# A change to a kernel

A Trainium2 kernel in raw Bass. Each change is traced through the code before it is run; then its result is given, and at the end why.

## The inputs

From the reference program:

~~~python
D_MODEL = 1024
BATCH = 1
SEQ = 256
DEPTH = 2
DEC_BATCH = 8
DEC_SEQ = 1
PAST_LEN = 1024
PAGE_SIZE = 128
N_EVEN = (DEPTH + 1) // 2
N_ODD = DEPTH // 2
MIX_WIDTH = D_MODEL
CONV_CH = MIX_WIDTH // 2
CONV_GROUPS = 8
CONV_W = 3
SGU_CH = MIX_WIDTH // 2
SGU_GROUPS = 4
SGU_GROUP_CH = SGU_CH // SGU_GROUPS
CHUNK = 128
N_HEADS = 16
HEAD_DIM = MIX_WIDTH // N_HEADS
N_KV_HEADS = 4
GROUP = N_HEADS // N_KV_HEADS
ROPE_DIM = HEAD_DIM // 4
ROPE_THETA = 500000.0
IDX_HEADS = 8
IDX_DIM = 64
IDX_ROPE_DIM = IDX_DIM // 4
TOPK_MAX = 256
Q_BLOCK = 64
D_FF = 256 * ((8 * D_MODEL // 3 + 255) // 256)
N_EXPERTS = 8
TOP_K = 2
D_EXPERT = D_MODEL
ALPHA = (2 * DEPTH) ** 0.25
BETA = (8 * DEPTH) ** -0.25
LN_EPS = 1e-5
EVEN_IN = 3 * CONV_CH + 2 * SGU_CH
EVEN_SPLITS = [CONV_CH, 2 * CONV_CH, 3 * CONV_CH, 3 * CONV_CH + SGU_CH]
Q_END = N_HEADS * HEAD_DIM
K_END = Q_END + N_KV_HEADS * HEAD_DIM
V_END = K_END + N_KV_HEADS * HEAD_DIM
QI_END = V_END + IDX_HEADS * IDX_DIM
~~~

The reference program's inputs, by name, type and shape:

~~~text
x_prompt: float32 [1, 256, 1024]
x_sample: float32 [8, 1, 1024]
cache_k: float32 [1, 80, 128, 4, 64]
cache_v: float32 [1, 80, 128, 4, 64]
cache_kidx: float32 [1, 80, 128, 64]
state_conv: float32 [1, 8, 2, 512]
page_table: int32 [8, 8]
ln1_g: float32 [2, 1024]
ln1_b: float32 [2, 1024]
ln2_g: float32 [2, 1024]
ln2_b: float32 [2, 1024]
w_in_even: float32 [1, 1024, 2560]
conv_w: float32 [1, 3, 512]
sgu_ln_g: float32 [1, 512]
sgu_ln_b: float32 [1, 512]
sgu_w: float32 [1, 4, 128, 128]
sgu_b: float32 [1, 4, 128]
w_out_even: float32 [1, 1024, 1024]
ffn_w1: float32 [1, 1024, 2816]
ffn_w3: float32 [1, 1024, 2816]
ffn_w2: float32 [1, 2816, 1024]
w_in_odd: float32 [1, 1024, 2120]
w_out_odd: float32 [1, 1024, 1024]
router_w: float32 [1, 1024, 8]
router_b: float32 [1, 8]
moe_w1: float32 [1, 8, 1024, 1024]
moe_w3: float32 [1, 8, 1024, 1024]
moe_w2: float32 [1, 8, 1024, 1024]
~~~

## The kernel

This version passes the check below. Parts that the changes do not touch are left out, as marked.

~~~python
from contextlib import ExitStack
import numpy as np
import concourse.bass as bass
from concourse import mybir
F32 = mybir.dt.float32
I32 = mybir.dt.int32
U32 = mybir.dt.uint32
ALU = mybir.AluOpType
ACT = mybir.ActivationFunctionType
AX = mybir.AxisListType.X
P = 128
D = 1024
KD = D // P
TP, TS = 256, 8
T = TP + TS
CH = 512
FF = 2816
KF = FF // P
NE = 8
CAP = 104
# ... lines 21 to 28 left out
ALPHA = 4.0 ** 0.25
# ... lines 30 to 33 left out
NB = 4
V_LN1G, V_LN1B, V_LN2G, V_LN2B, V_SG, V_SB, V_CW, NVEC = 0, 16, 32, 48, 64, 68, 72, 84
QI, KI, KK, VV, QQ = 0, 4, 5, 7, 9
ROPED = [QI, QI + 1, QI + 2, QI + 3, KI, KK, KK + 1] + [QQ + c for c in range(KD)]
class Count:
    def __init__(self, sem):
        self.sem, self.base, self.k, self.phase = sem, 0, 0, 0
    def inc(self, ins, by=1):
        ins.then_inc(self.sem, by)
        self.k += by
        return self.base + self.k
    def enter(self, i, per):
        self.start, self.per = self.base + self.k, per
        self.base, self.k, self.phase = self.start + i * per, 0, self.start
    def leave(self, n):
        assert self.k == self.per, (self.k, self.per)
        self.base, self.k = 0, self.start + n * self.per
        self.phase = 0
def build(nc, x_prompt, x_sample, cache_k, cache_v, cache_kidx, state_conv, page_table,
# ... lines 53 to 57 left out
    with ctx:
        ctx.enter_context(nc.allow_non_contiguous_dma(reason="small tables and packed vectors"))
        def sb(name, shape, dt=F32):
            return ctx.enter_context(nc.sbuf_tensor(name, shape, dt))
# ... lines 62 to 69 stand in the diff
        scr = sb("scr", [P, 6144])
        cache = sb("cache", [P, 2048])
# ... lines 72 to 74 left out
        ones = sb("ones", [P, P])
        one8 = sb("one8", [8, P])
        vecraw = cache[0:NVEC, 0:P]
        vec = sb("vec", [P, NVEC])
        mean = sb("mean", [P, T])
        var = sb("var", [P, T])
        rstd = sb("rstd", [P, T])
        silu = sb("silu", [P, 2, T])
# ... lines 83 to 88 left out
        wrb = sb("wrb", [1, NE])
        ktv = sb("ktv", [P, 2, 512])
# ... lines 91 to 97 stand in the diff
        key = sb("key", [P, 4], I32)
        sst = sb("sst", [P, 8])
        lgr = sb("lgr", [P, 3, 8])
# ... lines 101 to 106 stand in the diff
        tg = sb("tg", [P, 3, 8, 2])
# ... lines 108 to 123 left out
        before = square[:, 3, :]
        all1 = square[:, 4, :]
        ps = [ctx.enter_context(nc.psum_tensor(f"ps{i}", [P, 512], F32)) for i in range(8)]
# ... lines 127 to 143 left out
        S = [scr[:, 2048 + 1024 * i:3072 + 1024 * i].rearrange("p (u h s) -> p u h s", u=2, h=2) for i in range(2)]
# ... lines 145 to 147 left out
        kiw = cache[:, 0:KD * 136].rearrange("p (k n) -> p k n", k=KD)
# ... lines 149 to 153 left out
        SS = slot[1][:, 0:1032]
        PTs = slot[1][:, 1032:2184].rearrange("p (r q) -> p r q", r=9)
        om = [slot[1][:, 2184 + 256 * i:2440 + 256 * i] for i in range(2)]
# ... lines 157 to 177 stand in the diff
        silug = silu[:].rearrange("p a t -> p (a t)")[:, 0:2 * CAP].rearrange("p (a s) -> p a s", a=2)
        def slab(s, k, n):
            return slot[s][:, 0:k * n].rearrange("p (k n) -> p k n", k=k)
        consts_in, x_in, even_in, idx_in = sem("consts_in"), sem("x_in"), sem("even_in"), sem("idx_in")
        slab_in = [sem(f"slab_in{s}") for s in range(NSLOT)]
        pool_consts, causal_w = sem("pool_consts"), sem("causal_w")
        group_done = sem("group_done")
        group_free = sem("group_free")
# ... lines 186 to 191 stand in the diff
        z_done, z_t, z_copied = sem("z_done"), sem("z_t"), sem("z_copied")
# ... lines 193 to 217 left out
        zeros_ready, rows_cleared = sem("zeros_ready"), sem("rows_cleared")
# ... lines 219 to 223 left out
        S_EIN, S_EOUT, S_UP, S_UPLAST = (0, 1, 2, 3, 4), (5, 0), (1, 2, 3, 4, 5), 0
# ... lines 225 to 227 left out
        G_MIX = G_EIN + 20
        G_EOUT = G_MIX + 4
        G_UP = G_EOUT + KD
        G_DOWN = G_UP + 2 * KF
        G_OIN = G_DOWN + KD
# ... lines 233 to 237 left out
        def up_views(s):
            v = slot[s][:, :].rearrange("p (w k n) -> p w k n", w=2, k=KD)
            return v[:, 0], v[:, 1]
        @block.sync
        def _(sp):
# ... lines 243 to 289 left out
            for c in range(2):
                slot_free(S_OIN[3 + c], G_OIN + 14 + 4 * c)
                v = slab(S_OIN[3 + c], KD, 512)
                for i in range(4):
                    for a in range(2):
                        src = 512 * c + 256 * a + 64 * i
# ... lines 296 to 300 left out
            for c, s in enumerate(S_OOUT):
                slot_free(s, G_OOUT + 4 * (c + 1))
                for half in range(2):
                    v = slab(s, KD, 512)[64 * half:64 * half + 64]
                    for j in range(2):
                        src = w_out_odd[0, 512 * j + 256 * half:512 * j + 256 * half + 256, 512 * c:512 * c + 512]
                        load(s, v[:, 4 * j:4 * j + 4, :], src.rearrange("(i d) n -> d i n", d=64))
            def load_expert(s, e):
                if s < 4:
                    for v, w in zip(up_views(s), (moe_w1[0], moe_w3[0])):
                        src = w[bass.ds(e, 1), :, 256 * s:256 * s + 256]
                        load(s, v, src.rearrange("e (k p) n -> p (e k) n", p=P))
                else:
                    src = moe_w2[0][bass.ds(e, 1), :, 512 * (s - 4):512 * (s - 4) + 512]
# ... lines 315 to 335 left out
            with sp.Fori(1, n) as i:
                for s in range(NSLOT):
                    sp.wait_ge(group_done, G_MOE + (i - 1) * G_EXP + (2 * (s + 1) if s < 4 else KD + 2 + s - 3))
# ... lines 339 to 348 left out
        def _(pool):
            pool.memset(ones[:], 1.0 / D).then_inc(pool_consts, 1)
            pool.memset(one8[:], 1.0).then_inc(pool_consts, 1)
            pool.iota(iota8[:], pattern=[[1, 8]], base=0, channel_multiplier=0,
                      allow_small_or_imprecise_dtypes=True).then_inc(pool_consts, 1)
            pool.iota(iotac[:], pattern=[[1, ROUNDS * CAP]], base=1, channel_multiplier=0,
                      allow_small_or_imprecise_dtypes=True).then_inc(pool_consts, 1)
            for t in range(3):
                pool.iota(tg[:, t, :, 0], pattern=[[0, 8]], base=P * t, channel_multiplier=1,
                          allow_small_or_imprecise_dtypes=True).then_inc(pool_consts, 1)
            pool.memset(eps[:], EPS).then_inc(pool_consts, 1)
            n = 0
            for dst, src in ((vecraw[0:16], ln1_g.rearrange("l (c p) -> (l c) p", p=P)),
                             (vecraw[16:32], ln1_b.rearrange("l (c p) -> (l c) p", p=P)),
                             (vecraw[32:48], ln2_g.rearrange("l (c p) -> (l c) p", p=P)),
# ... lines 364 to 372 left out
                pool.dma_start(dst, src).then_inc(even_in, 16)
# ... lines 374 to 380 left out
            for pg in range(NPG):
                src = page_table[:, pg:pg + 1].rearrange("b a -> a b").to_broadcast([16, TS])
                pool.dma_start(idx[16 * pg:16 * pg + 16, 0, :], src).then_inc(idx_in, 16)
            pool.dma_start(digit[:], c_digit[:, :]).then_inc(idx_in, 16)
            pool.wait_ge(even_in, 16 * 12)
            pool.affine_select(out=wsr, in_=wsr, pattern=[[0, 4], [-1, P]], compare_op=ALU.is_ge, fill=0.0,
                               base=0, channel_multiplier=1).then_inc(causal_w, 1)
# ... lines 388 to 393 left out
            def gather_k(n, j):
                pool.indirect_dma_start(out=kraw[n % 2][j], out_offset=None, in_=krows,
                                        in_offset=off(1 + n // 2, 2 * j + n % 2)).then_inc(k_in[n % 2][j], 16)
            def gather_v(b):
# ... lines 398 to 404 stand in the diff
                pool.tensor_tensor((mean, rstd)[q % 2][:], hT[:, n, :], rope[:, 0, :], ALU.mult).then_inc(cosd, 1)
            pool.wait_ge(group_free, G_EOUT)
# ... lines 407 to 413 stand in the diff
                cosine(q, q)
# ... lines 415 to 454 left out
            with pool.Fori(0, n) as i:
                pool.wait_ge(group_done, G_MOE + (i - 1) * G_EXP + KD + 2)
                gather_x(i + 2)
                pool.wait_ge(group_free, G_MOE + (i + 1) * G_EXP)
                pool.dma_start(r_rows[bass.ds(i * CAP, CAP), :], orow).then_inc(rows_stored, 16)
# ... lines 460 to 469 left out
        def _(pe):
            done = Count(group_done)
            loads = [Count(s) for s in slab_in]
            got = [0]
            def arrived(s, by=16):
                loads[s].k += by
                pe.wait_ge(slab_in[s], loads[s].base + loads[s].k)
            def bank():
                g = done.base + done.k
# ... lines 479 to 487 stand in the diff
                done.inc(mm)
            def stats(c, n, src, sq, ready):
                if c == 0 and got[0]:
                    pe.wait_ge(var_done, got[0])
                pe.wait_ge(*ready)
                squares[0] += 1
                pe.wait_ge(sq_done, squares[0])
                pe.matmul(ps[4][:, 0:T], ones[:], src[:, c, :], start=(c == 0), stop=(c == n - 1))
                mm = pe.matmul(ps[5][:, 0:T], ones[:], sq[:, c, :], start=(c == 0), stop=(c == n - 1))
                if c == n - 1:
# ... lines 498 to 503 stand in the diff
                    for j in range(4):
                        c = 4 * n + j
                        group(lambda k: slab(s, KD, 512)[:, k, P * j:P * j + P], rhs, KD)
                        if c:
                            stats(c - 1, KD, rT, sqT, (group_free, g0 + c))
                stats(KD - 1, KD, rT, sqT, (group_free, g0 + KD))
# ... lines 510 to 518 left out
            pe.wait_ge(group_free, KD)
            for n, s in enumerate(S_EIN):
                arrived(s)
                for j in range(4):
                    group(lambda k: slab(s, KD, 512)[:, k, P * j:P * j + P], x, KD)
                if n == 1:
                    pe.wait_ge(even_in, 16 * 12)
                    pe.wait_ge(causal_w, 1)
                    pe.wait_ge(pool_consts, 8)
                    pe.transpose(ps[6][:, 0:NVEC], vecraw, square[0:NVEC, 0, 0:NVEC])
                    for c in range(4):
                        mm = pe.transpose(ps[6][:, 128 + 16 * c:144 + 16 * c], str_[:, P * c:P * c + P], square[0:16, 0, 0:16])
                    mm.then_inc(even_t, 1)
# ... lines 532 to 536 left out
                if n == 3:
                    pe.wait_ge(x_ready, 4)
# ... lines 539 to 554 left out
            for c in range(4):
# ... lines 556 to 576 stand in the diff
                    for s in pr:
                        arrived(s)
                    for j in range(2):
                        c = 4 * i + 2 * pair + j
# ... lines 581 to 588 stand in the diff
                            pe.wait_ge(ki_copied, c - 1)
# ... lines 590 to 608 stand in the diff
            def dots(u):
                t, c0 = u // 2, 2 * (u % 2)
                L = P * (t + 1)
                for half in range(2):
                    if u == 0:
                        pe.wait_ge(x_copied, 3)
                    else:
                        pe.wait_ge(rel_done, 2 * (u - 1) + half + 1)
                    for c in range(2):
                        mm = pe.matmul(ps[5 + half][:, 256 * c:256 * c + L],
                                       hT[64 * half:64 * half + 64, QI + c0 + c, P * t:P * t + P],
                                       hT[64 * half:64 * half + 64, KI, 0:L], start=True, stop=True)
# ... lines 621 to 635 stand in the diff
            pe.wait_ge(wrow_done, 1)
            pe.matmul(ps[7][:, 64:192], pick[:], wrow, start=True, stop=True)
# ... lines 638 to 645 stand in the diff
            pe.wait_ge(roped, 5)
# ... lines 647 to 650 left out
            for half in range(2):
                for j in range(4):
# ... lines 653 to 662 stand in the diff
                    pe.matmul(ps[5 + e][:, :], wm[:, 2 * half + e, :], relB[:, 512 * half:512 * half + 512],
                              start=(half == 0), stop=(half == 1))
            for half in range(2):
# ... lines 666 to 682 stand in the diff
                    pe.wait_ge(roped, 7)
                    pe.wait_ge(group_free, G_OIN + 10)
# ... lines 685 to 689 left out
                if i == 5:
# ... lines 691 to 695 left out
                    pe.transpose(ps[6][0:8, 128:192], hT[0:64, KI, TP:T], square[0:64, 0, 0:64]).then_inc(tok_t, 1)
# ... lines 697 to 716 left out
            def logits(u):
                t, c0 = u // 4, 2 * (u % 4)
                L = P * (t + 1)
# ... lines 720 to 881 left out
            with pe.Fori(0, n) as i:
# ... lines 883 to 897 left out
                pe.wait_ge(group_free, done.base + KD)
# ... lines 899 to 909 left out
        def _(act):
            norms, cen = [0], [0]
            def squares(n, src, ready):
                for c in range(n):
                    act.wait_ge(ready[0], ready[1] + c + 1)
                    act.activation(sqT[:, c, :], src[:, c, :], ACT.Square).then_inc(sq_done, 1)
# ... lines 916 to 922 stand in the diff
                for c in range(n):
                    cen[0] += 1
# ... lines 925 to 955 stand in the diff
            def relus(u):
                L = P * (u // 2 + 1)
                for half in range(2):
                    v = 2 * u + half
                    act.wait_ge(dots_done, v + 1)
                    if v >= 2:
# ... lines 962 to 994 stand in the diff
                        act.copy(ktv[:, t, :], ps[5 + t][:, :]).then_inc(tok_copied, 1)
                if i == 5:
                    act.wait_ge(tok_t, 2)
                    act.copy(kvs[:], ps[5][0:8, :]).then_inc(tok_copied, 1)
                    act.copy(kit[:, 0:2, :], ps[6][:, 0:128].rearrange("p (t d) -> p t d", t=2)).then_inc(tok_copied, 1)
                    act.copy(kit[0:8, 2, :], ps[6][0:8, 128:192]).then_inc(tok_copied, 1)
            def k_copy(n, jj, j):
# ... lines 1002 to 1005 left out
                act.copy(KT[n % 2][:, j, jj, :], ps[i % 2][:, :]).then_inc(k_copied, 1)
            def exps(u, half):
                L = P * (u // 4 + 1)
                act.wait_ge(lg_read, 2 * u + half + 1)
                for c in range(2):
                    col = 4 * (u % 2) + 2 * half + c
                    row_ = S[u % 2][:, half, c, 0:L]
                    ins = act.activation(row_, row_, ACT.Exp, bias=stat[:, col:col + 1], scale=0.125,
                                         accum_out=stat[:, 8 + col:9 + col])
                ins.then_inc(exp_done, 1)
# ... lines 1016 to 1077 left out
            act.wait_ge(rows_cleared, 16)
            n = act.value_load(npass[0:1, 0:1], min_val=NE, max_val=ROUNDS * NE)
            with act.Fori(0, n) as i:
                for m in range(KD):
                    act.wait_ge(group_done, G_MOE + i * G_EXP + m + 1)
                    act.wait_ge(group_free, G_MOE + i * G_EXP + m - 1)
                    act.activation(silug[:, m % 2, :], ps[(G_MOE + m) % NB][:, 0:CAP], ACT.Silu).then_inc(silu_done, 1)
            for t in range(3):
                m = P if t < 2 else 8
                act.wait_ge(fvar, t + 1)
                act.activation(fin[0:m, t, 14:15], fin[0:m, t, 13:14], ACT.Sqrt, bias=eps[0:m, 0:1]).then_inc(fstd, 1)
        @block.vector
        def _(dve):
            V = nc.vector
            chain = Count(dchain)
            free = Count(group_free)
            norms = [0]
            def mark(ins):
                return chain.inc(ins)
            def link(ins):
                dve.wait_ge(dchain, chain.inc(ins))
# ... lines 1099 to 1109 stand in the diff
                link(V.tensor_scalar(mean[:], ps[4][:, 0:T], scale, None, ALU.mult))
                link(V.tensor_tensor(var[:], mean[:], mean[:], ALU.mult))
                V.scalar_tensor_tensor(out=var[:], in0=ps[5][:, 0:T], scalar=scale, in1=var[:],
# ... lines 1113 to 1124 stand in the diff
            V.memset(tokg[:], 0.0)
            for c in range(KD):
                free.inc(V.tensor_copy(xT[:, c, :], filled()[:, 0:T]))
            dve.wait_ge(group_free, KD)
# ... lines 1129 to 1144 left out
            V.tensor_scalar(idx[:, 2, :], idxf[:], 2.0, 1.0, ALU.mult, ALU.add).then_inc(idx_done, 1)
# ... lines 1146 to 1167 left out
            for t in range(2):
                ins = V.tensor_copy(vtok[:, t, :], ps[6 + t][:, :])
            ins.then_inc(vt_copied, 1)
            for c in range(4):
                free.inc(V.tensor_tensor(yT[:, c, :], filled()[:, 0:T], hT[:, 8 + c, :], ALU.mult))
            dve.wait_ge(x_ready, 4)
            for g in range(4):
                b = filled()
                V.tensor_tensor(yT[:, 4 + g, 0:TP], b[:, 0:TP], hT[:, 12 + g, 0:TP], ALU.mult)
                link(V.tensor_scalar(css, hT[:, 16 + g, TP:T], w00[:, 0, g:g + 1], w00[:, 1, g:g + 1],
                                     ALU.mult, ALU.add))
                free.inc(V.tensor_tensor(yT[:, 4 + g, TP:T], css, hT[:, 12 + g, TP:T], ALU.mult))
                dve.wait_ge(group_free, free.k)
            dve.wait_ge(z_t, 1)
# ... lines 1182 to 1211 stand in the diff
                q = ropes[0]
                n = ROPED[q]
                dve.wait_ge(rot_done, q + 1)
                link(V.tensor_tensor(var[:], ps[4][:, 0:T], rope[:, 1, :], ALU.mult))
                dve.wait_ge(cosd, q + 1)
# ... lines 1217 to 1228 stand in the diff
            swp = ps[7][:, 0:32].rearrange("p (c b) -> p c b", c=4)
            V.tensor_copy(qv[lo, 0, 0], raw[lo])
            V.tensor_copy(qv[hi, 1, 1], raw[hi])
# ... lines 1232 to 1239 left out
            def weigh(u):
                t, c0 = u // 2, 2 * (u % 2)
                L = P * (t + 1)
                if u == 0:
                    dve.wait_ge(sc_clear, 2)
                for half in range(2):
                    v = 2 * u + half
                    dve.wait_ge(rel_done, v + 1)
                    for c in range(2):
                        wgt = wit[:, t, 2 * (c0 + c) + half:2 * (c0 + c) + half + 1]
                        ins = V.scalar_tensor_tensor(out=sc[:, t, 0:L], in0=rel[half][:, c, 0:L], scalar=wgt,
                                                     in1=sc[:, t, 0:L], op0=ALU.mult, op1=ALU.add)
                        if c == 0:
                            link(ins)
                    ins.then_inc(rel_used, 1)
                    dve.wait_ge(rel_used, v + 1)
            def select(t, rounds):
                L = P * (t + 1)
                dst = work[:, t, 0:L]
                for i in rounds:
                    src = dst if i else sc[:, t, 0:L]
                    link(V.max(out=mx8p[:], in_=src))
                    link(V.match_replace(out=dst, in_to_replace=mx8p[:], in_values=src, imm_value=TAKEN))
                if i == TOPK_P // 8 - 1:
                    link(V.scalar_tensor_tensor(out=dst, in0=dst, scalar=TAKEN / 2, in1=tri[:, 256 - L:256],
                                                op0=ALU.is_gt, op1=ALU.max))
# ... lines 1266 to 1271 left out
            def refine(s):
# ... lines 1273 to 1280 left out
                else:
                    V.tensor_scalar(ki, b, -1.0, float(1 << (28 - 4 * s)), ALU.add, ALU.mult).then_inc(key_read, 1)
# ... lines 1283 to 1285 left out
                    link(V.tensor_tensor(kt, kx, digit[:, s + 1:s + 2], ALU.bitwise_xor))
# ... lines 1287 to 1303 stand in the diff
            radix(7)
            link(V.memset(cache[:, 1088:1856], 0.0))
            for j in range(2):
                q = hT[:, QQ + 4 * j:QQ + 4 * j + 4, TP:T].rearrange("p x b -> p b x")
                for half, rows in ((0, lo), (1, hi)):
                    at = slice(16 + 8 * j + 4 * half, 20 + 8 * j + 4 * half)
                    ins = V.tensor_copy(qw[rows, j, :, at], q[rows])
            ins.then_inc(qw_done, 1)
            def masked_logits(u):
                t = u // 4
                L = P * (t + 1)
                if u >= 2:
                    dve.wait_ge(pt_done, 2 * (u - 1))
                for half in range(2):
                    dve.wait_ge(lg_done, 2 * u + half + 1)
                    dst = S[u % 2][:, half, :, 0:L]
# ... lines 1320 to 1327 left out
            def probs(u):
                L = P * (u // 4 + 1)
                for half in range(2):
# ... lines 1331 to 1333 left out
                    for c in range(2):
                        row_ = S[u % 2][:, half, c, 0:L]
                        ins = V.tensor_scalar(row_, row_, stat[:, 16 + col + c:17 + col + c], None, ALU.mult)
# ... lines 1337 to 1381 left out
            for j in range(2):
# ... lines 1383 to 1389 stand in the diff
            link(V.tensor_copy(lgr[0:8, 2, :], ps[6][0:8, 16:24]))
# ... lines 1391 to 1403 left out
            V.tensor_tensor(choice[:, 2], choice[:, 0], choice[:, 1], ALU.add).then_inc(chosen, 1)
# ... lines 1405 to 1530 left out
    row = np.arange(P)
# ... lines 1532 to 1545 left out
    first = (row % 16).astype(np.uint32) << np.uint32(28)
    first = np.where(row % 16 >= 8, first ^ np.uint32(0x80000000), first ^ np.uint32(0xFFFFFFFF)).astype(np.uint32)
# ... lines 1548 to 1576 left out
    got = run_bass_kernel_spmd(nc, [arrays], core_ids=[0])
    return tuple(got.results[0][f"out_{i}"] for i in range(len(OUTPUTS)))
~~~

## The check

Each version is built for the chip and then run in the instruction-level simulator with its race detector on. The run must end, and the outputs must be finite and agree with the reference within bounds. A version can fail by a data race, a semaphore race, a deadlock, NaN or inf, wrong values, a read of memory that it has not written, or a refusal by the build. The simulator fills memory that was never written with NaN and refuses most reads of bytes that still belong to an earlier tile. The race detector takes semaphore waits and drains, with what follows from them, as order. Queue order serves between TensorE's matmuls and transposes, except in the row-tile case below; on another engine it does not order a compute instruction's write after an earlier compute instruction's read, whatever the distance. It also counts as data races, when nothing orders them, two engines on one PSUM bank and 32-partition quadrant, reads included; two matmuls from different row tiles of one tiling mode into one bank and quadrant; and two Pool instructions in which different Q7 cores both read or both write the same 16 partitions, the cores being counted from each operand's start partition. A wait on an engine's compute instruction covers its earlier compute instructions. Most reads of SBUF or PSUM bytes last written under another tensor's name are refused, padding included.

## Change 1, to the kernel above

~~~diff
--- before.py
+++ after.py
@@ -62,8 +62,9 @@
         def sem(name):
             return ctx.enter_context(nc.semaphore(name))
         slot = [sb(f"slot{i}", [P, 4096]) for i in range(NSLOT)]
-        xT = sb("xT", [P, KD, T])
-        rT = sb("rT", [P, KD, T])
+        xw = sb("xw", [P, KD, T + 2])
+        rw = sb("rw", [P, KD, T + 2])
+        xT, rT = xw[:, :, 0:T], rw[:, :, 0:T]
         sqT = sb("sqT", [P, KD, T])
         hT = sb("hT", [P, KF, T])
         yT = sb("yT", [P, KD, T])
@@ -91,7 +92,6 @@
         kvs = sb("kvs", [8, 512])
         kit = sb("kit", [P, 3, 64])
         wit = sb("wit", [P, 2, 8])
-        wiT = sb("wiT", [8, T])
         stat = sb("stat", [P, 24])
         qiB = sb("qiB", [P, 8, 32])
         digit = sb("digit", [P, 8], I32)
@@ -101,6 +101,8 @@
         top = sb("top", [P, 3, 8])
         mxi = sb("mxi", [P, 3, 8], U32)
         topi = sb("topi", [P, 3, 8])
+        strip = sb("strip", [P, 2])
+        fc = topi[:, 0, :]
         gate = sb("gate", [P, 4, 3])
         choice = sb("choice", [P, 3, 3, 8])
         place = sb("place", [P, 3, 8])
@@ -157,21 +159,22 @@
         eqk = slot[1][:, 2696:3728]
         maskw = yT[:, 0:2, :].rearrange("p c t -> p (c t)")[:, 0:512].rearrange("p (s m) -> p s m", s=4)
         tri = yT[:, 2, 0:256]
+        wiT = yT[0:8, 3, :]
         tail = hT[:, 17:22, :].rearrange("p c t -> p (c t)")
         bdiag, dmask, lim, thr0 = tail[:, 0:128], tail[:, 128:136], tail[:, 136:137], tail[:, 137:138]
         hmask = [tail[:, 138 + 256 * i:394 + 256 * i] for i in range(2)]
         pickq = tail[:, 650:682]
         flat2 = lambda a: a[:].rearrange("p c t -> p (c t)")
-        kraw = [[flat2(a)[:, 1024 * i:1024 * i + 1024] for a in (rT, sqT) for i in range(2)],
+        kraw = [[flat2(a)[:, 1024 * i:1024 * i + 1024] for a in (rw, sqT) for i in range(2)],
                 [slot[2][:, 1024 * i:1024 * i + 1024] for i in range(4)]]
         KT = [slot[s][:, :].rearrange("p (b j x) -> p b j x", b=4, j=2) for s in (3, 0)]
-        vraw = [flat2(rT)[:, 0:2048], slot[2][:, 0:2048], flat2(sqT)[:, 0:2048], slot[2][:, 2048:4096],
+        vraw = [flat2(rw)[:, 0:2048], slot[2][:, 0:2048], flat2(sqT)[:, 0:2048], slot[2][:, 2048:4096],
                 slot[3][:, 0:2048], slot[0][:, 0:2048], slot[3][:, 2048:4096], slot[0][:, 2048:4096]]
         flat = lambda a: a[:].rearrange("p c t -> p (c t)")
         xrow = flat(hT)[:, 0:3072].rearrange("p (t d) -> p t d", t=3)
         hg = flat(hT)[:, 3072:3072 + KD * CAP].rearrange("p (c s) -> p c s", c=KD)
         xgT = flat(hT)[:, 4000:4000 + KD * CAP].rearrange("p (c s) -> p c s", c=KD)
-        xg = flat(rT)[0:CAP, 0:D]
+        xg = flat(rw)[0:CAP, 0:D]
         orow = flat(yT)[0:CAP, 0:D]
         sel = scr[:, 0:3 * NE * CAP].rearrange("p (t e s) -> p t e s", t=3, e=NE)
         res = scr[:, :].rearrange("p (t k d) -> p t k d", t=3, k=2)
@@ -186,6 +189,9 @@
         silu_done = sem("silu_done")
         even_t, even_tc = sem("even_t"), sem("even_tc")
         sq_done = sem("sq_done")
+        strips_done, part_done, rg_done = sem("strips_done"), sem("part_done"), sem("rg_done")
+        fold_done, hid_done, biased = sem("fold_done"), sem("hid_done"), sem("biased")
+        strip_ready = sem("strip_ready")
         stats_done, var_done, std_done = sem("stats_done"), sem("var_done"), sem("std_done")
         centred, x_ready = sem("centred"), sem("x_ready")
         vt_done, vt_copied = sem("vt_done"), sem("vt_copied")
@@ -398,7 +404,10 @@
                 pool.indirect_dma_start(out=vraw[b], out_offset=None, in_=vrows,
                                         in_offset=off(0, b)).then_inc(v_in[b % 2], 16)
             def cosine(q, group):
-                pool.wait_ge(group_free, G_OIN + group + 1)
+                if q < 4:
+                    pool.wait_ge(biased, 4)
+                else:
+                    pool.wait_ge(group_free, G_OIN + group + 1)
                 if q >= 2:
                     pool.wait_ge(roped, q - 1)
                 n = ROPED[q]
@@ -407,7 +416,7 @@
             for b in range(TS):
                 pool.indirect_dma_start(out=kiraw[:, b], out_offset=None, in_=kirows,
                                         in_offset=off(0, b)).then_inc(ki_in, 16)
-            pool.wait_ge(x_ready, 4 + 2 * KD)
+            pool.wait_ge(group_done, G_OIN + 4)
             for j in range(4):
                 gather_k(0, j)
             for q in range(5):
@@ -479,9 +488,11 @@
                 if done.phase + done.k >= NB:
                     pe.wait_ge(group_free, g - (NB - 1))
                 return ps[(done.phase + done.k) % NB]
-            def group(lhs, rhs, n, m=P, ready=None):
+            def group(lhs, rhs, n, m=P, ready=None, mid=None):
                 out = bank()[0:m, 0:T]
                 for k in range(n):
+                    if mid and k == n // 2:
+                        mid()
                     if ready:
                         pe.wait_ge(*ready(k))
                     mm = pe.matmul(out, lhs(k), rhs(k), start=(k == 0), stop=(k == n - 1))
@@ -498,6 +509,36 @@
                     mm.then_inc(stats_done, 1)
                     got[0] += 1
             squares = [0]
+            def strips(c, src, ready):
+                if c == 1:
+                    pe.wait_ge(var_done, got[0])
+                pe.wait_ge(*ready)
+                squares[0] += 2
+                pe.wait_ge(sq_done, squares[0])
+                for a, (v, k) in enumerate(((src, c - 1), (sqT, c - 1), (src, c), (sqT, c))):
+                    mm = pe.matmul(ps[4][32 * a:32 * a + 32, 0:T], ones[:, 0:32], v[:, k, :],
+                                   start=(c == 1), stop=(c == KD - 1))
+                if c == KD - 1:
+                    mm.then_inc(strips_done, 1)
+            def totals():
+                got[0] += 1
+                pe.wait_ge(strip_ready, 1)
+                pe.wait_ge(part_done, got[0] - 1)
+                pe.matmul(ps[4][:, 0:T], strip[:, 0:1].to_broadcast([P, P]), var[:], start=True, stop=True)
+                pe.matmul(ps[5][:, 0:T], strip[:, 1:2].to_broadcast([P, P]), var[:], start=True,
+                          stop=True).then_inc(stats_done, 1)
+            def opening(blocks, raw, scaled, g0, scaled0):
+                for i, lhs in enumerate(blocks):
+                    out = bank()[:, 0:T + 2]
+                    for k in range(KD):
+                        if i == 0:
+                            if k == KD - 2:
+                                strips(KD - 1, raw, (group_free, g0 + KD))
+                            pe.wait_ge(rg_done, scaled0 + k + 1)
+                        if i == 1 and k == 1:
+                            totals()
+                        mm = pe.matmul(out, lhs(k), scaled[:, k, :], start=(k == 0), stop=(k == KD - 1))
+                    done.inc(mm)
             def proj_with_stats(slots, rhs, g0, by=16):
                 for n, s in enumerate(slots):
                     arrived(s, by)
@@ -556,21 +597,25 @@
                 mm = pe.transpose(ps[7][0:8, P * c:P * c + P], hT[:, 16 + c, TP:T], ident)
             mm.then_inc(z_t, 1)
             pe.wait_ge(group_free, G_EOUT)
-            proj_with_stats(S_EOUT, y, G_EOUT)
-            def up(s, xin):
-                arrived(s, 32)
+            for n, sl in enumerate(S_EOUT):
+                arrived(sl)
+                for j in range(4):
+                    c = 4 * n + j
+                    group(lambda k: slab(sl, KD, 512)[:, k, P * j:P * j + P], y, KD)
+                    if c in (2, 4, 6):
+                        strips(c - 1, rT, (group_free, G_EOUT + c))
+            def up(s, by=32, first=False):
+                arrived(s, by)
                 for j in range(2):
                     for a, v in enumerate(up_views(s)):
-                        first = (lambda k: (x_ready, 4 + k + 1)) if s == S_UP[0] and j == 0 and a == 0 else None
-                        group(lambda k: v[:, k, P * j:P * j + P], xin, KD, ready=first)
-            with pe.Fori(0, 2) as i:
-                done.enter(i, 20)
-                for s in S_UP:
-                    loads[s].enter(i, 32)
-                    up(s, x)
-                    loads[s].leave(2)
-                done.leave(2)
-            up(S_UPLAST, x)
+                        ready = (lambda k: (x_ready, 4 + k + 1)) if first and j == 0 and a == 0 else None
+                        group(lambda k: v[:, k, P * j:P * j + P], lambda k: rT[:, k, :], KD, ready=ready)
+            arrived(S_UP[0], 32)
+            a, b = up_views(S_UP[0])
+            opening([lambda k, v=v, j=j: v[:, k, P * j:P * j + P] for j in range(2) for v in (a, b)],
+                    rT, xw, G_EOUT, 0)
+            for n, sl in enumerate(S_UP[1:] + S_UP + (S_UPLAST,)):
+                up(sl, first=(n == 0))
             for i in range(2):
                 for pair in range(2):
                     pr = S_DOWN[2 * pair:2 * pair + 2]
@@ -581,8 +626,8 @@
                         first = (lambda k: (group_free, G_UP + 2 * k + 2)) if c == 0 else None
                         group(lambda k: slab(pr[k // 11], 11, 256)[:, k % 11, P * j:P * j + P],
                               lambda k: hT[:, k, :], KF, ready=first)
-                        if c:
-                            stats(c - 1, KD, rT, sqT, (group_free, G_DOWN + c))
+                        if c in (2, 4, 6):
+                            strips(c - 1, xT, (group_free, G_DOWN + c))
                         if c == 0:
                             pe.wait_ge(ki_in, 16 * TS)
                         if c >= 2:
@@ -590,19 +635,20 @@
                         for a in range(4):
                             mm = pe.transpose(ps[6 + c % 2][:, P * a:P * a + P], kiraw[:, c, P * a:P * a + P], ident)
                         mm.then_inc(ki_t, 1)
-            stats(KD - 1, KD, rT, sqT, (group_free, G_DOWN + KD))
             pe.wait_ge(idx_in, 16 * 14)
-            pe.wait_ge(var_done, got[0])
             turned = []
             def rotate(n, g):
                 q = len(turned)
-                pe.wait_ge(group_free, G_OIN + g + 1)
+                if q < 4:
+                    pe.wait_ge(biased, q + 1)
+                else:
+                    pe.wait_ge(group_free, G_OIN + g + 1)
                 if q:
                     pe.wait_ge(roped, q)
                 pe.matmul(ps[4][:, 0:T], rot, hT[:, n, :], start=True, stop=True).then_inc(rot_done, 1)
                 turned.append(n)
-            def oin(w, j, m=P, ready=None):
-                group(lambda k: w[:, k, P * j:P * j + m], x, KD, m=m, ready=ready)
+            def oin(w, j, m=P, ready=None, mid=None):
+                group(lambda k: w[:, k, P * j:P * j + m], x, KD, m=m, ready=ready, mid=mid)
             def tally(s):
                 pe.wait_ge(ge_done, s + 1)
                 pe.matmul(ps[7][:, 288 + s:289 + s], bdiag, sst[:, 1:2], start=True, stop=True).then_inc(tally_done, 1)
@@ -621,15 +667,16 @@
                     mm.then_inc(dots_done, 1)
             wqi, wkk, wq = slab(5, KD, 512), slab(1, KD, 512), [slab(2, KD, 512), slab(3, KD, 512)]
             arrived(5)
-            oin(wqi, 0, ready=lambda k: (x_ready, 4 + KD + k + 1))
-            for j in range(1, 4):
-                oin(wqi, j)
-                rotate(QI + j - 1, j - 1)
+            opening([lambda k, j=j: wqi[:, k, P * j:P * j + P] for j in range(4)], xT, rw, G_DOWN, KD)
             pe.wait_ge(kiw_in, 32)
-            oin(kiw, 0)
+            pe.wait_ge(var_done, got[0])
+            oin(kiw, 0, ready=lambda k: (x_ready, 4 + KD + k + 1))
+            rotate(QI, 0)
+            oin(kiw, 1, m=8, mid=lambda: rotate(QI + 1, 1))
+            arrived(1)
+            oin(wkk, 0, mid=lambda: rotate(QI + 2, 2))
             rotate(QI + 3, 3)
-            oin(kiw, 1, m=8)
-            rotate(KI, 4)
+            oin(wkk, 1, mid=lambda: rotate(KI, 4))
             pe.wait_ge(group_free, G_OIN + 6)
             for t in range(2):
                 pe.transpose(ps[7][:, 192 + 8 * t:200 + 8 * t], wiT[:, P * t:P * t + P], square[0:8, 0, 0:8])
@@ -638,8 +685,7 @@
             pe.wait_ge(roped, 4)
             pe.matmul(ps[7][:, 0:32].rearrange("p (c b) -> p c b", c=4), swap, hT[:, QI:QI + 4, TP:T],
                       start=True, stop=True).then_inc(prep_done, 1)
-            arrived(1)
-            oin(wkk, 0)
+            oin(wkk, 2, mid=lambda: rotate(KK, 6))
             pe.wait_ge(qi_ready, 1)
             pe.wait_ge(wm_done, 1)
             pe.wait_ge(ki_copied, TS)
@@ -653,10 +699,7 @@
                     mm = pe.matmul(ps[7][32 * j:32 * j + 32, 256 + 8 * half:264 + 8 * half],
                                    qiB[0:64, 4 * half + j, :], hT[0:64, KI, TP:T], start=True, stop=True)
             mm.then_inc(sdots_done, 1)
-            oin(wkk, 1)
-            rotate(KK, 6)
-            oin(wkk, 2)
-            rotate(KK + 1, 7)
+            oin(wkk, 3, mid=lambda: rotate(KK + 1, 7))
             pe.wait_ge(srel_done, 3)
             for e in range(2):
                 for half in range(2):
@@ -666,17 +709,15 @@
                 mm = pe.matmul(ps[7][:, 272:280], wm[:, 2 * half, :], relB[:, 1024 + 8 * half:1032 + 8 * half],
                                start=(half == 0), stop=(half == 1))
             mm.then_inc(sscore_done, 1)
-            oin(wkk, 3)
             pe.wait_ge(mask_in, 48)
-            dots(0)
             for i in range(KD):
                 if i % 4 == 0:
                     arrived(2 + i // 4, 128)
                 oin(wq[i // 4], i % 4)
                 if i:
                     rotate(QQ + i - 1, 10 + i - 1)
-                if i < 3:
-                    dots(i + 1)
+                if i < 4:
+                    dots(i)
                 if i >= 2:
                     tally(i - 2)
                 if i == 4:
@@ -916,7 +957,17 @@
             def ki_copy(b):
                 act.wait_ge(ki_t, b + 1)
                 act.copy(kiT[:, b], ps[6 + b % 2][:, :]).then_inc(ki_copied, 1)
-            def norm(n, dst, src, g, b):
+            def open_norm(raw, scaled, g0, g, b, beside=None):
+                act.mul(scaled[:, :, T], vec[:, g:g + KD], -1.0)
+                act.copy(scaled[:, :, T + 1], vec[:, b:b + KD])
+                for c in range(KD):
+                    act.wait_ge(group_free, g0 + c + 1)
+                    act.activation(sqT[:, c, :], raw[:, c, :], ACT.Square).then_inc(sq_done, 1)
+                    act.activation(scaled[:, c, 0:T], raw[:, c, :], ACT.Identity,
+                                   scale=vec[:, g + c:g + c + 1]).then_inc(rg_done, 1)
+                    if beside:
+                        beside(c)
+            def norm(n, dst, src, g, b, between=None):
                 norms[0] += 1
                 act.wait_ge(var_done, norms[0])
                 act.activation(rstd[:], var[:], ACT.Sqrt, bias=eps[:, 0:1]).then_inc(std_done, 1)
@@ -925,31 +976,42 @@
                     act.wait_ge(centred, cen[0])
                     act.activation(dst[:, c, :], src[:, c, :], ACT.Identity, scale=vec[:, g + c:g + c + 1],
                                    bias=vec[:, b + c:b + c + 1]).then_inc(x_ready, 1)
-            def silus(n, g0, first):
-                for m in range(n):
-                    act.wait_ge(group_done, g0 + 2 * m + 1)
-                    act.wait_ge(group_free, g0 + 2 * m - 2)
-                    act.activation(silu[:, m % 2, :], ps[(first + 2 * m) % NB][:, 0:T], ACT.Silu).then_inc(silu_done, 1)
+                    if between:
+                        between(c)
+            def silus(m):
+                if m < 2:
+                    act.wait_ge(fold_done, 2 * m + 1)
+                    act.activation(silu[:, m, :], silu[:, m, :], ACT.Silu,
+                                   bias=fc[:, 4 * m + 1:4 * m + 2]).then_inc(silu_done, 1)
+                    return
+                act.wait_ge(group_done, G_UP + 2 * m + 1)
+                if m < 4:
+                    act.wait_ge(hid_done, m - 1)
+                else:
+                    act.wait_ge(group_free, G_UP + 2 * m - 2)
+                act.activation(silu[:, m % 2, :], ps[(G_UP + 2 * m) % NB][:, 0:T], ACT.Silu).then_inc(silu_done, 1)
             vT = hT[:, 16:20, :]
             squares(4, vT, (group_free, G_EIN))
             act.wait_ge(even_tc, 2)
             act.wait_ge(pool_consts, 8)
             norm(4, vT, vT, V_SG, V_SB)
-            squares(KD, rT, (group_free, G_EOUT))
-            norm(KD, xT, rT, V_LN1G, V_LN1B)
-            with act.Fori(0, 2) as i:
-                silus(10, G_UP + 20 * i, G_UP % NB)
-            silus(2, G_UP + 40, G_UP % NB)
-            for c in range(KD):
-                act.wait_ge(group_free, G_DOWN + c + 1)
-                act.activation(sqT[:, c, :], rT[:, c, :], ACT.Square).then_inc(sq_done, 1)
-                ki_copy(c)
-            norm(KD, xT, rT, V_LN2G, V_LN2B)
             act.wait_ge(zeros_ready, 1)
             act.dma_start(r_rows[NE * CAP:ROUNDS * NE * CAP, :].rearrange("(p a) (c q) -> p (a c) q", p=P, q=512),
                           silu[:].rearrange("p a t -> p (a t)")[:, 0:512].unsqueeze(1)
                           .to_broadcast([P, (ROUNDS - 1) * NE * CAP * 2 // P, 512])
                           ).then_inc(rows_cleared, 16)
+            open_norm(rT, xw, G_EOUT, V_LN1G, V_LN1B)
+            norm(KD, rT, rT, V_LN1G, V_LN1B, between=lambda c: silus(c // 4) if c in (3, 7) else None)
+            for m in range(2, KF):
+                silus(m)
+            open_norm(xT, rw, G_DOWN, V_LN2G, V_LN2B, beside=ki_copy)
+            def bias_qi(i):
+                act.wait_ge(fold_done, 4 + i + 1)
+                act.activation(hT[:, QI + i, :], hT[:, QI + i, :], ACT.Identity,
+                               bias=fc[:, 2 * i + 1:2 * i + 2]).then_inc(biased, 1)
+            norm(KD, xT, xT, V_LN2G, V_LN2B)
+            for i in range(4):
+                bias_qi(i)
             def evac(i, dst):
                 act.wait_ge(group_done, G_OIN + i + 1)
                 act.copy(dst, ps[(G_OIN + i) % NB][:, 0:T]).then_inc(group_free, 1)
@@ -962,33 +1024,31 @@
                         act.wait_ge(rel_used, v - 1)
                     src = ps[5 + half][:, :].rearrange("p (c s) -> p c s", c=2)[:, :, 0:L]
                     act.activation(rel[half][:, :, 0:L], src, ACT.Relu, scale=0.125).then_inc(rel_done, 1)
-            for i in range(4):
-                evac(i, hT[:, QI + i, :])
+            act.wait_ge(group_free, G_OIN + 4)
             evac(4, hT[:, KI, :])
             act.wait_ge(group_done, G_OIN + 6)
-            act.mul(wiT[:], ps[(G_OIN + 5) % NB][0:8, 0:T], 8.0 ** -0.5).then_inc(group_free, 1)
+            act.mul(wiT, ps[(G_OIN + 5) % NB][0:8, 0:T], 8.0 ** -0.5).then_inc(group_free, 1)
             act.wait_ge(mask_in, 48)
             act.mul(sc[:, 0, 0:P], tri[:, P:2 * P], NEG).then_inc(sc_clear, 1)
             act.mul(sc[:, 1, :], tri, NEG).then_inc(sc_clear, 1)
             evac(6, hT[:, KK, :])
+            evac(7, hT[:, KK + 1, :])
+            evac(8, hT[:, KK + 2, :])
             act.wait_ge(sdots_done, 1)
             for half in range(2):
                 act.activation(relB[:, 512 * half:512 * half + 512], ps[5 + half][:, :], ACT.Relu,
                                scale=0.125).then_inc(srel_done, 1)
             act.activation(relB[:, 1024:1040], ps[7][:, 256:272], ACT.Relu, scale=0.125).then_inc(srel_done, 1)
-            evac(7, hT[:, KK + 1, :])
-            evac(8, hT[:, KK + 2, :])
+            evac(9, hT[:, KK + 3, :])
             act.wait_ge(sscore_done, 1)
             for e in range(2):
                 act.copy(X[:, 0:1024].rearrange("q (c e p) -> q e c p", c=4, e=2)[:, e],
                          ps[5 + e][:, :].rearrange("q (c p) -> q c p", c=4)).then_inc(x_copied, 1)
             act.copy(X[:, 1024:1032], ps[7][:, 272:280]).then_inc(x_copied, 1)
-            evac(9, hT[:, KK + 3, :])
-            relus(0)
             for i in range(KD):
                 evac(10 + i, hT[:, QQ + i, :])
-                if i < 3:
-                    relus(i + 1)
+                if i < 4:
+                    relus(i)
                 if i == 4:
                     act.wait_ge(tok_t, 1)
                     for t in range(2):
@@ -1099,11 +1159,25 @@
             def filled(ahead=0):
                 dve.wait_ge(group_done, free.base + free.k + 1 + ahead)
                 return ps[(free.phase + free.k + ahead) % NB]
-            def residual(n):
+            def residual(n, out, x):
                 for c in range(n):
-                    free.inc(V.scalar_tensor_tensor(out=rT[:, c, :], in0=xT[:, c, :], scalar=ALPHA,
+                    free.inc(V.scalar_tensor_tensor(out=out[:, c, :], in0=x[:, c, :], scalar=ALPHA,
                                                     in1=filled()[:, 0:T], op0=ALU.mult, op1=ALU.add))
-            def norm(n, src):
+            folds, parts = [0], [0]
+            def fold(i, dst):
+                b = filled()
+                V.tensor_copy(fc[:, 2 * i:2 * i + 2], b[:, T:T + 2])
+                free.inc(V.tensor_tensor(dst, b[:, 0:T], rstd[:], ALU.mult))
+                dve.wait_ge(group_free, free.k)
+                V.scalar_tensor_tensor(out=dst, in0=var[:], scalar=fc[:, 2 * i:2 * i + 1], in1=dst,
+                                       op0=ALU.mult, op1=ALU.add).then_inc(fold_done, 1)
+                folds[0] += 1
+            def open_norm(src, step):
+                parts[0] += 1
+                dve.wait_ge(strips_done, parts[0])
+                V.tensor_copy(var[:], ps[4][:, 0:T]).then_inc(part_done, 1)
+                norm(KD, src, step)
+            def norm(n, src, step=None):
                 norms[0] += 1
                 scale = float(KD // n)
                 dve.wait_ge(stats_done, norms[0])
@@ -1113,12 +1187,22 @@
                                        op0=ALU.mult, op1=ALU.subtract).then_inc(var_done, 1)
                 dve.wait_ge(std_done, norms[0])
                 link(V.reciprocal(rstd[:], rstd[:]))
+                if step:
+                    link(V.tensor_tensor(var[:], mean[:], rstd[:], ALU.mult))
+                    step(-1)
                 at = [mark(V.tensor_tensor(src[:, 0, :], src[:, 0, :], mean[:], ALU.subtract))]
                 for c in range(n):
                     if c + 1 < n:
                         at.append(mark(V.tensor_tensor(src[:, c + 1, :], src[:, c + 1, :], mean[:], ALU.subtract)))
                     dve.wait_ge(dchain, at[c])
                     V.tensor_tensor(src[:, c, :], src[:, c, :], rstd[:], ALU.mult).then_inc(centred, 1)
+                    if step:
+                        step(c)
+            V.memset(silu[:], 0.0).then_inc(zeros_ready, 1)
+            link(V.memset(strip[:], 0.0))
+            for row in range(4):
+                ins = V.memset(strip[32 * row:32 * row + 1, row % 2:row % 2 + 1], 1.0)
+            ins.then_inc(strip_ready, 1)
             V.memset(lgr[:], 0.0)
             V.memset(place[:], 0.0)
             V.memset(fin[:], 1.0)
@@ -1182,30 +1266,44 @@
             V.tensor_copy(zrow, ps[6][0:10, :]).then_inc(z_copied, 1)
             dve.wait_ge(z_t, 2)
             V.tensor_copy(vrow, ps[7][0:8, :]).then_inc(z_copied, 1)
-            residual(KD)
-            norm(KD, rT)
+            residual(KD, rT, xT)
+            dve.wait_ge(rows_cleared, 16)
+            def open_hidden(m):
+                dve.wait_ge(silu_done, m + 1)
+                dve.wait_ge(fold_done, folds[0])
+                V.scalar_tensor_tensor(out=hT[:, m, :], in0=hT[:, m, :], scalar=fc[:, 4 * m + 3:4 * m + 4],
+                                       in1=silu[:, m, :], op0=ALU.add, op1=ALU.mult).then_inc(hid_done, 1)
+            def up_step(c):
+                if c == -1:
+                    fold(0, silu[:, 0, :])
+                if c == 1:
+                    fold(1, hT[:, 0, :])
+                if c == 3:
+                    fold(2, silu[:, 1, :])
+                if c == 4:
+                    open_hidden(0)
+                if c == 7:
+                    fold(3, hT[:, 1, :])
+                    open_hidden(1)
+            open_norm(rT, up_step)
             def hidden(m, dst):
                 filled(1)
                 b = ps[(free.phase + free.k + 1) % NB]
                 free.inc(V.tensor_tensor(dst, silu[:, m % 2, :], b[:, 0:T], ALU.mult), 2)
             silus = Count(silu_done)
-            with dve.Fori(0, 2) as i:
-                free.enter(i, 20)
-                silus.enter(i, 10)
-                for m in range(10):
-                    silus.k += 1
-                    dve.wait_ge(silu_done, silus.base + silus.k)
-                    hidden(m, hT[:, bass.ds(i * 10 + m, 1), :].rearrange("p a t -> p (a t)"))
-                silus.leave(2)
-                free.leave(2)
+            silus.k += 2
+            for m in range(2, 20):
+                silus.k += 1
+                dve.wait_ge(silu_done, silus.base + silus.k)
+                hidden(m, hT[:, m, :])
             for m in range(2):
                 silus.k += 1
                 dve.wait_ge(silu_done, silus.base + silus.k)
                 hidden(m, hT[:, 20 + m, :])
-            residual(KD)
-            norm(KD, rT)
-            V.memset(silu[:], 0.0).then_inc(zeros_ready, 1)
-            free.k += 18
+            residual(KD, xT, rT)
+            after = {-1: 0, 1: 1, 3: 2, 7: 3}
+            open_norm(xT, lambda c: fold(after[c], hT[:, QI + after[c], :]) if c in after else None)
+            free.k += 14
             lo, hi = slice(0, 64), slice(64, P)
             ropes = [0]
             def turn():
@@ -1217,12 +1315,12 @@
                 V.tensor_tensor(hT[:, n, :], (mean, rstd)[q % 2][:], var[:], ALU.add).then_inc(roped, 1)
                 ropes[0] += 1
             link(V.memset(qiB[:], 0.0))
-            for q in range(4):
-                turn()
+            turn()
             dve.wait_ge(group_free, G_OIN + 6)
             V.tensor_copy(wrow.rearrange("h (b q) -> h b q", b=8),
                           wiT[:, TP:T].unsqueeze(2).to_broadcast([8, 8, 16])).then_inc(wrow_done, 1)
-            turn()
+            for q in range(4):
+                turn()
             dve.wait_ge(prep_done, 1)
             qv = qiB[:, :, 0:16].rearrange("p b (a c e) -> p a e c b", a=2, e=2)
             raw = hT[:, QI:QI + 4, TP:T]
@@ -1287,17 +1385,15 @@
             dve.wait_ge(x_copied, 3)
             link(V.tensor_tensor(X[:, 1024:1032], X[:, 1024:1032], dmask, ALU.add))
             radix(0)
-            weigh(0)
-            weigh(1)
             for i in range(KD):
                 if i >= 2:
                     refine(i - 2)
                     radix(i - 1)
-                if i < 2:
-                    weigh(2 + i)
+                if i < 4:
+                    weigh(i)
                 turn()
-                if 1 <= i < 5:
-                    select(0, range(2 * i - 2, 2 * i))
+                if 2 <= i < 6:
+                    select(0, range(2 * i - 4, 2 * i - 2))
                 if i >= 4:
                     select(1, range(2 * i - 8, 2 * i - 6))
             refine(6)
@@ -1383,7 +1479,7 @@
                 ins = V.tensor_copy(yT[:, 4 * j:4 * j + 4, TP:T],
                                     ps[0][:, 32 * j:32 * j + 32].rearrange("p (b g) -> p g b", b=8))
             ins.then_inc(so_done, 1)
-            residual(KD)
+            residual(KD, rT, xT)
             norm(KD, rT)
             dve.wait_ge(route_done, 3)
             V.tensor_copy(lgr[:, 0:2, :], ps[6][:, 0:16].rearrange("p (t e) -> p t e", t=2))
~~~

### Trace

1. Hunks in order.
- `xw`, `rw` are [P,8,266]; `xT`, `rT` become their 0:T views.
- `wiT` moves to `yT[0:8,3,:]`; `strip` is new; `fc` aliases `topi`.
- `kraw`, `vraw`, `xg` go through `rw`. Seven semaphores are new.
- Pool: `cosine` waits on `biased`; `gather_k(0)` waits on `group_done`.
- PE: `strips`/`totals` on ps[4], ps[5]; `opening` with 266 columns; unrolled `up`; rotations moved into groups; `dots` one trip later.
- ACT: `open_norm`, in-place norms, new `silus`, `bias_qi`, evacuations reordered.
- DVE: `fold`, `open_norm`, `open_hidden`, early silu memset, unrolled hidden, shifted `weigh`/`select`.

2. Algebra. `scaled` holds g·r, then -g in column T and b in T+1. The group gives W(g·r), W(-g), W(b). `fold` computes bank·rstd + (mean·rstd)·fc[2i]; the bias fc[2i+1] comes later. Blocks run w1 m0, w3 m0, w1 m1, w3 m1, so silu bias `4*m+1` is 1 and 5, and `4*m+3` is 3 and 7. Four folds fill fc's 8 columns exactly. Bank width is 266 of 512.

3. Strips. Calls are c=1,3,5 in the loop and 7 at k=6 of the opening. Quadrants 0 and 2 hold sums of r, 1 and 3 of squares. Does one start flag clear a neighbour? The Trainium skill's PSUM page puts the zero region at bank × written quadrants, and each matmul writes its own quadrant. `strip` has ones at rows 0 and 64 in column 0, and 32 and 96 in column 1, so ps[4] gets the mean and ps[5] the mean square. The zero memset is linked before the ones; `strip_ready` follows the last.

4. Counts. After the even norm got=1 and squares=4. Strips reach 12, then 20, matching eight `sq_done` each. `totals` makes got 2 and waits `part_done` 1; later 3 and 2. DVE `norms` is 2 then 3, matching `stats_done`. The `var` copy is read by PE before stats_done, and DVE rewrites `var` only after that wait. ps[4] reuse by strips waits var_done.

5. First opening, progress. Bank use g=G_UP waits group_free G_UP-3. rg_done 8 needs only residuals and ACT. fold(0) needs G_UP+1 done. ACT's `silus(0)` follows centred 4 and fold_done 1; DVE waits silu_done 1 at c=4, after centred 5 was issued. `silus(1)` needs fold_done 3 and centred 8; fold(2) was at c=3 and centred 8 precedes step(7). No cycle.

6. Silu slots. m=2 waits hid_done 1, m=3 hid_done 2, m=4 group_free G_UP+6, which is hidden(2). DVE's Count starts at 2, so m=2 waits 3. The zero DMA still reads `silu` when fold(0) might write? `dve.wait_ge(rows_cleared, 16)` stands before.

7. Down reads hT[:,0]. group_free G_UP+2 now comes from fold(1), before `open_hidden(0)`. Is the final write uncovered? The down group's `bank()` first waits G_DOWN-3, raised by a hidden() after both open_hidden instructions. A wait on an engine's compute instruction covers its earlier compute instructions, so it is ordered.

8. Unrolling. Slabs: one opening, then 4+5+1, eleven in total, 22 pairs of groups. Each slot still adds 32 per arrival; group numbers are unchanged.

9. Residuals. The first writes rT from xT, the second xT from rT. ACT writes scaled chunk c only after group_free g0+c+1, whose residual has read that chunk. The second opening overwrites rT with g·r after the up matmuls and the residual. In the in-place norm DVE writes `src` after std_done, behind ACT's reads; stats_done covers PE's reads. `opening` itself reads the scaled copy.

10. Second side: ki_copy(c) waits ki_t c+1. PE at c=2 needs squares of chunk 1, behind ki_copy(0), whose transpose was issued at c=0. At c=7 of strips, ki_copy(6) needs ki_t 7, already issued.

11. `gather_k(0)` overwrites rw and sqT. group_done G_OIN+4 is after all four opening groups and strips; ACT's writes reached PE through rg_done. Later norms touch xT only. Flat width 2128 holds 2048.

12. `mean`/`rstd`/`var` reuse. Pool waits biased 4, so fold_done 8, after the last centring and fold. The DVE turn writes `var` after rot_done 1, which reaches back only to fold_done 7. Can fold(3)'s read of `var` be open? `link(V.memset(qiB[:], 0.0))` waits a DVE instruction after that fold, which covers it.

13. Free counts. Four folds free the QI banks, so 18 becomes 14. ACT waits G_OIN+4 before its own increments. In `fold`, `fc` and `dst` are read back after `dve.wait_ge(group_free, free.k)`.

14. Rotations. kiw group 1 needs roped 1: DVE's single turn needs rot 1 and cosd 1. DVE then waits G_OIN+6, given by ACT after that group. wkk 0 needs roped 2, the next turn; wkk 1 issues rotation 5, which completes the four turns before prep. wkk 2 needs evac(6). wkk 3 needs evac(7), now ahead of the sdots wait, and roped 6. The KK turns are in left-out lines; the earlier order also needed roped 6 ahead of the scores.

15. Indexer. Trip 0: dots(0), relus(0), weigh(0). Trip 2: dots(2) needs rel_done 4, relus(2) needs rel_used 3 and 4 from weigh(1) in trip 1; tally(0) follows, and refine(0) waits it. Trip 3: relus(3) needs rel_used 5 and 6 from weigh(2). select(0) starts at 2 with weigh(0) and (1) done, and covers rounds 0 to 7 over trips 2 to 5; select(1) starts at 4, after weigh(3). The PE wait before the ktv transposes into ps[5], ps[6] is in left-out lines.

16. Memory. `wiT` lies beside yT chunks 0 to 2 for masks and tri; some other uses of chunk 3 are left out. It is written by ACT under the name yT before reads. Growth is 136 bytes against 1056 removed.

17. Forecast: every printed suspicion closes. The riskiest new access is `var` and `rstd` reused by rope after the folds, closed by the linked qiB memset and fold_done 8. The remainder is in left-out aliases of yT and xT.

Verdict before the run: it passes the check (chance of passing: 77 in 100).

### Result

The version passed the check.

## Why change 1 passed

A near version failed with a data race:

~~~text
RaceCondition: Serialization hazard (Pool instruction with Q7 core 0 writing SBUF partitions 32-47 then Pool instruction with Q7 core 2 writing SBUF partitions 32-47): the earlier instruction is Pool instruction #16 and engine Pool is only synchronized with Pool instructions through #14 when the current instruction issues; two Q7 cores both reading, or both writing, the same 16 SBUF partitions at the same time can corrupt data and hang the Pool engine (seen on trn2 hardware). Make the Pool engine wait for the earlier instruction's completion before it issues the current one.
Earlier instruction:
[cut]
~~~

From that version to this one:

~~~diff
--- before.py
+++ after.py
@@ -192,4 +192,5 @@
         strips_done, part_done, rg_done = sem("strips_done"), sem("part_done"), sem("rg_done")
         fold_done, hid_done, biased = sem("fold_done"), sem("hid_done"), sem("biased")
+        strip_ready = sem("strip_ready")
         stats_done, var_done, std_done = sem("stats_done"), sem("var_done"), sem("std_done")
         centred, x_ready = sem("centred"), sem("x_ready")
@@ -363,8 +364,4 @@
                           allow_small_or_imprecise_dtypes=True).then_inc(pool_consts, 1)
             pool.memset(eps[:], EPS).then_inc(pool_consts, 1)
-            pool.memset(strip[:], 0.0).then_inc(pool_consts, 1)
-            pool.wait_ge(pool_consts, 9)
-            for row in range(4):
-                pool.memset(strip[32 * row:32 * row + 1, row % 2:row % 2 + 1], 1.0).then_inc(pool_consts, 1)
             n = 0
             for dst, src in ((vecraw[0:16], ln1_g.rearrange("l (c p) -> (l c) p", p=P)),
@@ -526,4 +523,5 @@
             def totals():
                 got[0] += 1
+                pe.wait_ge(strip_ready, 1)
                 pe.wait_ge(part_done, got[0] - 1)
                 pe.matmul(ps[4][:, 0:T], strip[:, 0:1].to_broadcast([P, P]), var[:], start=True, stop=True)
@@ -568,5 +566,5 @@
                     pe.wait_ge(even_in, 16 * 12)
                     pe.wait_ge(causal_w, 1)
-                    pe.wait_ge(pool_consts, 13)
+                    pe.wait_ge(pool_consts, 8)
                     pe.transpose(ps[6][:, 0:NVEC], vecraw, square[0:NVEC, 0, 0:NVEC])
                     for c in range(4):
@@ -996,5 +994,5 @@
             squares(4, vT, (group_free, G_EIN))
             act.wait_ge(even_tc, 2)
-            act.wait_ge(pool_consts, 13)
+            act.wait_ge(pool_consts, 8)
             norm(4, vT, vT, V_SG, V_SB)
             act.wait_ge(zeros_ready, 1)
@@ -1202,4 +1200,8 @@
                         step(c)
             V.memset(silu[:], 0.0).then_inc(zeros_ready, 1)
+            link(V.memset(strip[:], 0.0))
+            for row in range(4):
+                ins = V.memset(strip[32 * row:32 * row + 1, row % 2:row % 2 + 1], 1.0)
+            ins.then_inc(strip_ready, 1)
             V.memset(lgr[:], 0.0)
             V.memset(place[:], 0.0)
~~~

The delicate new buffer is `strip`. Its ones sit at partitions 0, 32, 64 and 96, and `totals` uses them to fold ps[4] into mean and mean square.

The passing version writes them on Vector. `link(V.memset(strip[:], 0.0))` makes Vector wait for the zeros before `V.memset(strip[32 * row:32 * row + 1, ...], 1.0)` runs. `ins.then_inc(strip_ready, 1)` sits on the last memset and covers the earlier ones, and `pe.wait_ge(strip_ready, 1)` precedes both reads.

The near version did this on Pool. Cores are counted from each operand's start partition, so the row 1 memset, starting at 32, has core 0 write partitions 32-47. A Pool instruction starting at 0 reaches those partitions with core 2. The message gives this pair, with #16 as the earlier one and Pool synchronized only through #14. #16 is likely the row 1 memset, and #14 likely the zero memset covered by `pool.wait_ge(pool_consts, 9)`. The later instruction is not named; it is likely a wide Pool write after the loop, where no printed Pool wait covers the ones. The later `pe` and `act` waits on 13 do not hold Pool.

The deciding rule comes from the check and the message. The Trainium skill's GPSIMD page adds that consecutive Pool instructions are no barrier between cores. Moving the memsets to Vector removes the Q7 cores from these writes.

On a chip. No chip run of this version is shown, and a pass in the simulator leaves that open.

The trace in hindsight. Step 3 closed the strip writes: "The zero memset is linked before the ones; `strip_ready` follows the last." It did not name the Vector engine or raise the Q7 hazard, and step 17 put the main risk on `var` and `rstd` instead.

Step 11 is false in "Later norms touch xT only": the last hunk of change 1 ends with `residual(KD, rT, xT)` and `norm(KD, rT)`. Step 5 is false in "follows centred 4": the even norm already counted 4, so that wait is for 8, and "centred 5" and "centred 8" are 9 and 12.

The result settles, for the simulator, the left-out parts that steps 14, 15 and 16 rested on: the KK turns, the wait before the `ktv` transposes, and other uses of yT chunk 3.

To carry over. When a change adds small constant writes at partitions 32, 64 or 96, check which engine issues them: on Pool, count the Q7 cores from each start partition and look for a Pool wait before the next Pool instruction that writes those partitions from another start.
